# A change to a kernel

A Trainium2 kernel in raw Bass for eight cores. Each change is traced through the code before it is run; then its result is given, and at the end why.

## The inputs

From the reference program:

~~~python
D_MODEL = 1024
BATCH = 8
SEQ = 2048
DEPTH = 4
DEC_BATCH = 128
DEC_SEQ = 4
PAST_LEN = 16384
PAGE_SIZE = 128
W_A = D_MODEL
N_BLK_A = 8
BLK_A = W_A // N_BLK_A
W_B = D_MODEL
CONV_A = 4
CONV_B = 3
LRU_C = 8.0
ALPHA = (2.0 * DEPTH) ** 0.25
BETA = (8.0 * DEPTH) ** -0.25
LN_EPS = 1e-6
N_IN = 2 * W_A + 4 * W_B + 2 * D_MODEL
SPLITS = (W_A, 2 * W_A, 2 * W_A + W_B, 2 * W_A + 2 * W_B, 2 * W_A + 3 * W_B,
          2 * W_A + 4 * W_B, 2 * W_A + 4 * W_B + D_MODEL)
kernel_name = "hybrid_rglru_shortconv_adaln_deepnorm_step"
def setup_inputs(seed: int = 0) -> dict:
    key = jax.random.key(seed)
    ks = jax.random.split(key, 24)
    nrm = jax.random.normal
    f32 = jnp.float32
    a0 = jax.random.uniform(ks[12], (DEPTH, W_A), f32, 0.9, 0.999)
    return {
        "x_prompt": nrm(ks[0], (BATCH, SEQ, D_MODEL), f32),
        "x_sample": nrm(ks[1], (DEC_BATCH, DEC_SEQ, D_MODEL), f32),
        "state_rglru_h": 0.5 * nrm(ks[2], (DEPTH, DEC_BATCH, W_A), f32),
        "state_rglru_conv": nrm(ks[3], (DEPTH, DEC_BATCH, CONV_A - 1, W_A), f32),
        "state_sconv": 0.5 * nrm(ks[4], (DEPTH, DEC_BATCH, CONV_B - 1, W_B), f32),
        "c_prompt": nrm(ks[5], (BATCH, D_MODEL), f32),
        "c_sample": nrm(ks[6], (DEC_BATCH, D_MODEL), f32),
        "w_c": 0.5 * D_MODEL ** -0.5 * nrm(ks[7], (DEPTH, D_MODEL, 3 * D_MODEL), f32),
        "b_c": 0.01 * nrm(ks[8], (DEPTH, 3 * D_MODEL), f32),
        "w_in": D_MODEL ** -0.5 * nrm(ks[9], (DEPTH, D_MODEL, N_IN), f32),
        "conv_a_w": CONV_A ** -0.5 * nrm(ks[10], (DEPTH, CONV_A, W_A), f32),
        "conv_a_b": 0.01 * nrm(ks[11], (DEPTH, W_A), f32),
        "w_r": BLK_A ** -0.5 * nrm(ks[13], (DEPTH, N_BLK_A, BLK_A, BLK_A), f32),
        "b_r": 0.01 * nrm(ks[14], (DEPTH, W_A), f32),
        "w_i": BLK_A ** -0.5 * nrm(ks[15], (DEPTH, N_BLK_A, BLK_A, BLK_A), f32),
        "b_i": 0.01 * nrm(ks[16], (DEPTH, W_A), f32),
        "lru_lambda": jnp.log(a0) - jnp.log1p(-a0),
        "conv_b_w": CONV_B ** -0.5 * nrm(ks[17], (DEPTH, CONV_B, W_B), f32),
        "w_a_out": BETA * W_A ** -0.5 * nrm(ks[18], (DEPTH, W_A, D_MODEL), f32),
        "w_b_out": BETA * W_B ** -0.5 * nrm(ks[19], (DEPTH, W_B, D_MODEL), f32),
        "w_o": BETA * D_MODEL ** -0.5 * nrm(ks[20], (DEPTH, D_MODEL, D_MODEL), f32),
        "ln_g": 1.0 + 0.05 * nrm(ks[21], (DEPTH, D_MODEL), f32),
        "ln_b": 0.01 * nrm(ks[22], (DEPTH, D_MODEL), f32),
    }
~~~

## The kernel

This version passes the check below. Parts that the changes do not touch are left out, as marked.

~~~python
import contextlib
import numpy as np
import concourse.bass as bass
import concourse.mybir as mybir
from concourse.bass_utils import run_bass_kernel_spmd
F32 = mybir.dt.float32
BF16 = mybir.dt.bfloat16
AF = mybir.ActivationFunctionType
ALU = mybir.AluOpType
D = 1024
NCH = 8
DEPTH = 4
NCORES = 8
SEQ = 2048
NSB = 16
ST = 4
ALPHA = (2.0 * DEPTH) ** 0.25
# ... lines 18 to 24 stand in the diff
    def __init__(self, name, solo=False):
        self.name = name
        self.solo = solo
        self.w = None
        self.rs = []
        self.const = False
class Op:
    __slots__ = ("eng", "fn", "deps", "sem", "val", "inc", "cost", "lat", "tbl", "idx", "start", "finish", "dma", "lock", "xfer")
ENGS = ("pe", "act", "dve", "pool", "sp")
SYNC_LAT = 0.08
TBL_SWITCH = 1.3
WINDOW = 100
PRIO_Q = 0.4
HOLD = 8
class Prog:
# ... lines 40 to 48 left out
    def add(self, eng, fn, reads=(), writes=(), dma=None, cost=0.3, lat=0.0, tbl=0, lock=False, xfer=0.0):
# ... lines 50 to 62 left out
        op.cost = cost
        op.lat = lat
# ... lines 65 to 67 left out
        op.dma = dma
        op.lock = lock
        op.xfer = xfer
# ... lines 71 to 76 left out
        else:
            if dma not in self.dsem:
                self.dsem[dma] = self.stack.enter_context(self.nc.semaphore("dsem_" + dma))
                self.dcnt[dma] = 0
            self.dcnt[dma] += 16
            op.sem = self.dsem[dma]
# ... lines 83 to 99 left out
    def schedule(self):
        pend = {e: list(self.q[e]) for e in ENGS}
# ... lines 102 to 180 left out
    def emit(self):
# ... lines 182 to 207 left out
        with nc.Block() as block:
            @block.tensor
            def _(e):
                run("pe", e)
            @block.scalar
            def _(e):
                run("act", e)
            @block.vector
            def _(e):
                run("dve", e)
            @block.gpsimd
            def _(e):
                run("pool", e)
            @block.sync
            def _(e):
# ... lines 223 to 230 left out
def _build(nc, stack):
    P = Prog(nc, stack)
    def dram(name, shape, kind):
        return nc.dram_tensor(name, shape, F32, kind=kind).ap()
# ... lines 235 to 237 left out
    cvec_d = dram("cvec", [17, D], "ExternalInput")
    prm_d = dram("prm", [64, D], "ExternalInput")
    wmain_d = dram("wmain", [DEPTH * UNITS_PER_LAYER, 128, 2048], "ExternalInput")
    wc_d = dram("wc", [DEPTH * 12, 128, 2048], "ExternalInput")
    ident_d = dram("ident", [128, 128], "ExternalInput")
# ... lines 243 to 246 left out
    def sb(name, shape, dt=F32):
        return stack.enter_context(nc.sbuf_tensor(name, shape, dt))
    def grid(name):
        return [[Buf(f"{name}{c}_{n}") for n in range(3)] for c in range(NCH)]
    X = sb("X", [128, NCH, TW])
    HN = sb("HN", [128, NCH, SEQ + 64], BF16)
    YA = sb("YA", [128, NCH, TW], BF16)
    YB = sb("YB", [128, NCH, TW], BF16)
    MG = sb("MG", [128, NCH, 576], BF16)
    XB, YAB, YBB, MGB = grid("X"), grid("YA"), grid("YB"), grid("MG")
    HNB = [[Buf(f"HN{c}_{n}") for n in range(5)] for c in range(NCH)]
    WB = [sb(f"WB{i}", [128, 2048], BF16) for i in range(NWB)]
    WBB = [Buf(f"WB{i}") for i in range(NWB)]
    WG = sb("WG", [128, 2048], BF16)
    WGB = Buf("WG")
    PRM = sb("PRM", [128, NCH, 64])
    PRMB = Buf("PRM")
    SST = sb("SST", [128, NCH, 96])
    SSTB = [Buf(f"SST{c}") for c in range(NCH)]
    PST = sb("PST", [128, DEPTH, NCH, 6])
    PSTB = [[Buf(f"PST{l}_{c}") for c in range(NCH)] for l in range(DEPTH)]
    MOD = sb("MOD", [128, 2, 24, 17])
# ... lines 269 to 271 left out
    SH = sb("SH", [128, DEPTH, NCH])
    S1 = sb("S1", [128, DEPTH, NCH])
    HBR = sb("HBR", [128, DEPTH, NCH])
    HBI = sb("HBI", [128, DEPTH, NCH])
    DERB = Buf("DER")
    IDN = sb("IDN", [128, 128])
    IDNB = Buf("IDN")
    ONES = sb("ONES", [128, 128])
    ONESB = Buf("ONES")
    class Ring:
        def __init__(self, name, n, w, dt=F32):
            t = sb(name, [128, n * w], dt)
            self.t = t
            self.ap = [t[:, i * w:(i + 1) * w] for i in range(n)]
            self.b = [Buf(f"{name}{i}") for i in range(n)]
            self.n = n
            self.k = 0
        def next(self):
            i = self.k
            self.k = (i + 1) % self.n
# ... lines 292 to 298 stand in the diff
        RP[nm, "s"] = Ring("S" + nm, 1 if nm == "TAB" else n, narrow)
    RP["XAb", "p"] = Ring("PXAb", 2, 512, BF16)
    RP["XAb", "s"] = Ring("SXAb", 2, 64, BF16)
    RP["R", "p"] = Ring("PR", 1, 512)
    RP["R", "s"] = Ring("SR", 1, 64)
    RP["G", "s"] = Ring("SG", 2, 64)
    LT = sb("LT", [128, 4 * 512])
    LTA = [LT[:, i * 512:(i + 1) * 512] for i in range(4)]
    LTB = [Buf(f"LT{i}") for i in range(4)]
    lt = {"k": 0, "io": 0}
    def next_lt():
        k = lt["k"]
        lt["k"] = (k + 1) % 4
        return LTA[k], LTB[k]
    def next_io():
        k = lt["io"]
        lt["io"] = 1 - k
        return k, LT[:, k * 1024:(k + 1) * 1024], LTB[2 * k:2 * k + 2]
    STA = sb("STA", [128, 4, 12])
# ... lines 318 to 325 stand in the diff
    AXX = mybir.AxisListType.X
    PS = [stack.enter_context(nc.psum_tensor(f"PS{i}", [128, 1024], F32)) for i in range(4)]
    BANKB = [Buf(f"BANK{i}", True) for i in range(8)]
    psn = {p.name for p in PS}
    def bank(i):
        return PS[i // 2][:, (i % 2) * 512:(i % 2) * 512 + 512]
    state = {"n": 0}
    used = [0, 1, 2, 3]
    held = [0, 0, 0, 0]
    def next_pair(hold=0):
        state["n"] += 1
        n = state["n"]
        k = min((i for i in range(4) if held[i] <= n), key=lambda i: used[i])
        used[k] = n + 4
        held[k] = n + hold
        return k
    def parts(t):
        r = [(t % 2, (t % 2) * 512, 512, "p")]
        if t == 1:
            r.append((2, 1024, 64, "s"))
        return r
    def home(t, kind):
        return (t, t * 512) if kind == "p" else (4, SEQ)
    def spread(base, extra):
        out = []
        for i, x in enumerate(base):
            out += x
            out += extra.get(i, [])
        return out
    NST = 4 * DEPTH
    cast = {}
    for l in range(1, DEPTH):
        us = [l * UNITS_PER_LAYER + i for i in range(1, UNITS_PER_LAYER)]
        if l == 1:
            where = [(2 + i // 16, i % 16 // 2) for i in range(32)] + [(4, i * NCH // 12) for i in range(12)]
        else:
            where = [(4 * l - 3 + i // 11, (i % 11) * NCH // 11) for i in range(44)]
        for u, w in zip(us, where):
            cast.setdefault(w, []).append(("W", u))
    def step(ex, j, *atoms):
        ex[j] = ex.get(j, []) + list(atoms)
    plan = [("IN",), ("H", 0, 0), ("H", 0, 1)]
    plan += [("M", 0, u) for u in (0, 4, 1, 5, 2, 6, 3, 7)]
    plan += [("HE", 0, 0), ("HE", 0, 1), ("RX",)]
    for s in range(NST + 1):
        a, la = s % 4, s // 4
# ... lines 372 to 384 stand in the diff
        l = la + 1
        if l < DEPTH:
            eight = [("M", l, u) for u in (0, 4, 1, 5, 2, 6, 3, 7)]
            if l == 1:
                per = {2: eight}
            else:
                per = {0: eight[:4], 1: eight[4:]}
            per.setdefault(2, []).extend([("M", l, 8), ("M", l, 9)] if l > 1 else [])
            per[3] = [("M", l, 10), ("M", l, 11)] if l > 1 else [("M", l, u) for u in (8, 9, 10, 11)]
            for i, m in enumerate(per.get(a, [])):
                step(ex, i * 5 // 8 if s == 2 else 2 * i + 1, m)
        if s >= 2:
            if ly < DEPTH - 1:
                step(ex, -1, ("LA", y, ly))
                step(ex, 5 if s == 2 else 3, ("LB", y, ly))
            elif y < 2:
                step(ex, -1, ("LN", y, ly))
                step(ex, 5, ("Y", y))
            elif s == NST:
                step(ex, 0, ("E", 2, 0))
                step(ex, 2, ("E", 2, 1))
# ... lines 406 to 424 stand in the diff
            plan += cast.get((s, j), [])
            plan += ex.get(j, [])
        if s > 0:
            plan += [("P3", b, lb, jj) for jj in range(4)]
    plan += [("E", 3, 0), ("E", 3, 1)]
    xsc_d = nc.dram_tensor("xsc", [4, 128, NCH * 512], F32, kind="Internal").ap()
    XSCB = [[Buf(f"XSC{i}_{c}") for c in range(NCH)] for i in range(4)]
    scr_d = nc.dram_tensor("scr", [DEPTH * UNITS_PER_LAYER, 128, 2048], BF16, kind="Internal").ap()
    SCRB = [Buf(f"SCR{i}") for i in range(DEPTH * UNITS_PER_LAYER)]
    def units_of(at):
# ... lines 435 to 440 stand in the diff
            return [(at[1], at[2] * UNITS_PER_LAYER + 25 + 2 * at[3] + (k == "BB"))]
        if k == "P3":
            return [(at[1], at[2] * UNITS_PER_LAYER + 41 + at[3])]
        return []
    def load_unit(dst, dstB, key, t, u, reads=()):
        plain = t is not None and (t > 0 or u >= UNITS_PER_LAYER) and u % UNITS_PER_LAYER > 0
# ... lines 447 to 453 stand in the diff
        else:
            P.add("sp", lambda e: e.dma_start(out=dst[:, :], in_=scr_d[u]), reads=[SCRB[u]], writes=[dstB],
                  dma=f"wh{key}", cost=0.4, lat=2.2, xfer=1.56)
    casts = []
    def cast_unit(u, after):
        k = len(casts)
        rd = [after] + ([SCRB[casts[k - 8]]] if k >= 8 else [])
        P.add("pool", lambda e: e.dma_start(out=scr_d[u], in_=wmain_d[u]), reads=rd, writes=[SCRB[u]],
              dma=f"pc{k % 8}", cost=0.6, lat=2.2, xfer=DMA_US)
        casts.append(u)
# ... lines 464 to 477 stand in the diff
        while ws["load"] < len(seq) and ws["load"] < ws["free"] + NWB:
            j = ws["load"]
            slot = j % NWB
            load_unit(WB[slot], WBB[slot], slot, *seq[j])
            ws["load"] += 1
    def ws_get():
        ws_pump()
        i = ws["get"]
        assert i < ws["load"]
        ws["get"] += 1
        return WB[i % NWB], WBB[i % NWB]
    def ws_release(n=1):
        ws["free"] += n
        ws_pump()
# ... lines 492 to 495 left out
    TBL = {AF.Tanh: 1, AF.Exp: 1, AF.Sqrt: 2, AF.Ln: 3}
    def act(out, in_, func, reads, writes, bias=None, scale=None):
        kw = {}
        nap = 0
        if bias is not None:
            kw["bias"] = bias
            nap += 0 if isinstance(bias, float) else 1
        if scale is not None:
            kw["scale"] = scale
            nap += 0 if isinstance(scale, float) else 1
        cost = (0.05 if in_ps(in_) else 0.093) + 0.093 * nap + fs(out) * 0.000833
        return P.add("act", lambda e: e.activation(out=out, in_=in_, func=func, **kw), reads, writes,
                     cost=cost, lat=0.17, tbl=TBL.get(func, 0))
    def ew(eng, fn, out, ins, reads, writes, ptr=False, rate=0.00104):
        n = fs(out)
        sbuf_ins = sum(1 for a in ins if not in_ps(a))
        if eng == "pool":
            cost, lock = 0.1 + n * (0.00217 if len(ins) > 1 else 0.0009), True
        else:
            fast = len(ins) == 1 and sbuf_ins == 1 and rate < 0.001
            cost = 0.068 + n * rate + (0.06 if ptr else 0.0)
            lock = (len(ins) > 1 and sbuf_ins > 1) or fast
        return P.add(eng, fn, reads, writes, cost=cost, lat=0.16, lock=lock)
    def tt(eng, out, in0, in1, op, reads, writes):
        return ew(eng, lambda e: e.tensor_tensor(out=out, in0=in0, in1=in1, op=op), out, [in0, in1], reads, writes)
    def ts(eng, out, in0, s1, op0, reads, writes):
        return ew(eng, lambda e: e.tensor_scalar(out=out, in0=in0, scalar1=s1, scalar2=None, op0=op0), out, [in0],
                  reads, writes, rate=0.00052)
    def stt(out, in0, scalar, in1, op0, op1, reads, writes):
        return ew("dve", lambda e: e.scalar_tensor_tensor(out=out, in0=in0, scalar=scalar, in1=in1, op0=op0, op1=op1),
                  out, [in0, in1], reads, writes, ptr=not isinstance(scalar, float))
    def cp(eng, out, in_, reads, writes):
        if eng == "act":
            return act(out, in_, AF.Copy, reads, writes)
        return ew(eng, lambda e: e.tensor_copy(out=out, in_=in_), out, [in_], reads, writes,
                  rate=0.00104 if in_ps(in_) else 0.00052)
    def mm_group(out, pairs, reads, writes, per=None):
        def fn(e):
            ins = None
            n = len(pairs)
            for i, (l_, r_) in enumerate(pairs):
                ins = e.matmul(out, l_, r_, start=(i == 0), stop=(i == n - 1))
            return ins
        if per is None:
            per = max(0.0285, 0.0025 + fs(out) / 2400.0)
        return P.add("pe", fn, reads, writes, cost=per * len(pairs), lat=0.25)
# ... lines 542 to 550 left out
    def rows_T(src_ap, nrows, eng="sp", lat=2.2):
        k, io, iob = next_io()
        P.add(eng, lambda e: e.dma_start(out=io[:nrows, :], in_=src_ap), writes=iob, dma=f"io{k}{eng}", cost=0.1, lat=lat,
              xfer=1.6)
        pr = next_pair()
        bb = [BANKB[2 * pr], BANKB[2 * pr + 1]]
        for c in range(NCH):
            transpose(PS[pr][:, c * 128:c * 128 + nrows], io[:nrows, c * 128:(c + 1) * 128], IDN[:nrows, :nrows],
                      reads=iob + [IDNB], writes=[bb[c // 4]])
        return PS[pr], bb
# ... lines 561 to 565 left out
        pst, bb = rows_T(src, r, lat=8.0)
# ... lines 567 to 581 left out
    def rstd(h, eps):
        k = 2 * h
        act(RS[:, k:k + 2, 0:1], MV[:, k:k + 2, 1:2], AF.Sqrt, [STB[h]], [STB[h]], bias=float(eps))
        P.add("dve", lambda e: e.reciprocal(out=RS[:, k:k + 2, 0:1], in_=RS[:, k:k + 2, 0:1]), [STB[h]], [STB[h]],
              cost=0.12, lat=0.16)
# ... lines 587 to 590 left out
    def raw_x(t, tb, sl, sB):
        pr = next_pair()
        bb = [BANKB[2 * pr], BANKB[2 * pr + 1]]
# ... lines 594 to 598 left out
    def entry(t, h):
        slots = []
        for tb in (2 * h, 2 * h + 1):
            if t == 0:
# ... lines 603 to 605 left out
                key = f"st{tb}"
            else:
                k, io, sB = next_io()
                sl = io.rearrange("p (a b) -> p a b", b=512)
                key = f"io{k}"
            src = xp_d[t * 512 + tb * 128:t * 512 + tb * 128 + 128, :].rearrange("r (a b) -> r a b", b=512)
            P.add("act" if t == 0 else "sp", lambda e, sl=sl, src=src: e.dma_start(out=sl, in_=src), reads=[IDNB] + LTB if t == 0 else [], writes=sB, dma=key,
                  cost=0.5, lat=2.2, xfer=1.6)
# ... lines 614 to 653 left out
    ex = {"k": 0}
    exslots = []
    def leave(t, h):
        n, c0 = t % 2, (t % 2) * 512
        l = DEPTH - 1
        if not exslots:
            gt, bt = RP["TZ", "p"], RP["BX", "p"]
            for k, (r, row) in enumerate(((gt, 11), (bt, 12))):
                rowap = prm_d[l * 16 + row:l * 16 + row + 1, :]
                src = bass.AP(rowap.tensor, rowap.offset, [[0, 128], [1, D]])
                P.add("sp", lambda e, r=r, src=src: e.dma_start(out=r.t[:, :], in_=src), writes=r.b, dma=f"gb{k}",
                      cost=0.5, lat=2.2, xfer=1.6)
            for nm in ("XA", "TR", "TI", "A"):
                exslots.append(RP[nm, "p"])
        gt, bt = RP["TZ", "p"], RP["BX", "p"]
        prs = []
        for i in range(2):
            tb = 2 * h + i
            pr = next_pair()
            prs.append(pr)
            for c in range(NCH):
                transpose(PS[pr][:, c * 128:(c + 1) * 128], X[:, c, c0 + tb * 128:c0 + tb * 128 + 128], IDN[:, :],
                          reads=[XB[c][n], IDNB], writes=[BANKB[2 * pr + c // 4]])
            stats([bank(2 * pr + q) for q in range(2)], h, i, [BANKB[2 * pr], BANKB[2 * pr + 1]])
        rstd(h, LN_EPS / (ALPHA * ALPHA))
        for i in range(2):
            tb = 2 * h + i
            pr = prs[i]
            k = ex["k"]
            ex["k"] = (k + 1) % 4
            r = exslots[k]
            o = r.t[:, :]
            act(o, PS[pr][:, :], AF.Identity, [BANKB[2 * pr], BANKB[2 * pr + 1], STB[h]], r.b,
                bias=RS[:, tb, 1:2], scale=RS[:, tb, 0:1])
            tt("dve", o, o, gt.t[:, :], ALU.mult, r.b + gt.b, r.b)
            tt("pool", o, o, bt.t[:, :], ALU.add, r.b + bt.b, r.b)
            r0 = t * 512 + tb * 128
            op = P.add("sp", lambda e, o=o, r0=r0: e.dma_start(out=yp_d[r0:r0 + 128, :], in_=o), reads=r.b,
                       dma=f"ex{k}", cost=0.5, lat=2.2, xfer=1.6)
            P.finals.append(op)
    def load_sst(l):
        pst, bb = rows_T(sst_d[l], 96)
        evict_T(pst, bb, 96, lambda c: SST[:, c:c + 4, :], lambda c: SSTB[c:c + 4])
    def store_rows(nr, src_fn, srcbufs, dst_ap):
        pr = next_pair()
        pst = PS[pr]
        bb = [BANKB[2 * pr], BANKB[2 * pr + 1]]
        for c in range(NCH):
            transpose(pst[:nr, c * 128:(c + 1) * 128], src_fn(c), IDN[:, :], reads=[srcbufs[c], IDNB],
                      writes=[bb[c // 4]])
        k, io, iob = next_io()
        for h in range(2):
            cp("act" if h else "dve", io[:nr, h * 512:(h + 1) * 512], pst[:nr, h * 512:(h + 1) * 512], [bb[h]], [iob[h]])
        op = P.add("sp", lambda e: e.dma_start(out=dst_ap, in_=io[:nr, :]), reads=iob, dma=f"so{k}", cost=0.1, lat=2.2,
                   xfer=1.6)
        P.finals.append(op)
    def store_x(t):
        for (n, c0, W, kind) in parts(t):
            xb = [XB[c][n] for c in range(NCH)]
            if kind == "p":
                for tb in range(4):
                    r0 = t * 512 + tb * 128
                    a0 = c0 + tb * 128
                    store_rows(128, lambda c, a0=a0: X[:, c, a0:a0 + 128], xb, yp_d[r0:r0 + 128, :])
            else:
                store_rows(64, lambda c: X[:, c, c0:c0 + 64], xb, ys_d)
    def inputs():
        P.add("sp", lambda e: e.dma_start(out=IDN[:, :], in_=ident_d), writes=[IDNB], dma="misc", cost=0.1, lat=2.2)
        P.add("pool", lambda e: e.memset(ONES[:, :], 1.0 / D), writes=[ONESB])
        P.add("act", lambda e: e.activation(out=ONES[:, :].bitcast(F32R), in_=ONES[:, :], func=AF.Copy),
              [ONESB], [ONESB])
        P.add("pool", lambda e: e.memset(PST[:, :, :, :], 0.0),
              writes=[PSTB[l][c] for l in range(DEPTH) for c in range(NCH)])
        k, io, iob = next_io()
        P.add("sp", lambda e: e.dma_start(out=io[:17, :], in_=cvec_d), writes=iob, dma="cv", cost=0.1, lat=2.2)
        pst, bb = rows_T(prm_d, 64)
        sc_ = SQF[:17, :, :].rearrange("p a b -> p (a b)")
        act(sc_, io[:17, :], AF.Tanh, iob, SQFB, scale=0.5)
        stt(io[:17, :], sc_, 1.0, io[:17, :], ALU.add, ALU.mult, iob + SQFB, iob)
        evict_T(pst, bb, 64, lambda c: PRM[:, c:c + 4, :], lambda c: [PRMB])
        pr_ = next_pair()
        pb_ = [BANKB[2 * pr_]]
        for c in range(NCH):
            transpose(PS[pr_][:, c * 17:(c + 1) * 17], io[:17, c * 128:(c + 1) * 128], IDN[:17, :17],
                      reads=iob + [IDNB], writes=pb_)
        ts("dve", SCTb[:, :, :], PS[pr_][:, 0:136].rearrange("p (c r) -> p c r", r=17), 0.5, ALU.mult, pb_, [SCTB])
        for l in range(DEPTH):
            def prm_col(i):
                return PRM[:, :, l * 16 + i]
# ... lines 743 to 756 stand in the diff
        pb = [BANKB[2 * pr]]
        j0 = 2 * u
        part, cc0 = j0 // 8, j0 % 8
        for h in range(2):
            mm_group(PS[pr][:, h * 17:(h + 1) * 17],
                     [(wb[:, kc * 256 + h * 128:kc * 256 + (h + 1) * 128], SCTb[:, kc, :]) for kc in range(NCH)],
                     reads=[SCTB, wbB], writes=pb)
        ws_release(1)
        acc = PS[pr][:, 0:34].rearrange("p (c r) -> p c r", r=17)
        bias = bc_last(PRM[:, cc0:cc0 + 2, l * 16 + 13 + part], 17)
        dst = MOD[:, l % 2, j0:j0 + 2, :]
        if part == 0:
            tt("dve", dst, acc, bias, ALU.add, pb + [PRMB], [MODB[l % 2][u]])
        elif part == 1:
            stt(dst, acc, 1.0, bias, ALU.add, ALU.add, pb + [PRMB], [MODB[l % 2][u]])
        else:
            stt(dst, acc, 0.25 / ALPHA, bias, ALU.mult, ALU.add, pb + [PRMB], [MODB[l % 2][u]])
    def modb(l, j):
        return MODB[l % 2][j // 2]
    def ln_stats(n, c0, W, kind, eps):
        pr = next_pair(HOLD)
        b1, b2 = 2 * pr, 2 * pr + 1
        ps1 = bank(b1)[:, 0:W]
        ps2 = bank(b2)[:, 0:W]
        ones = ONES[:, :].bitcast(F32R)
        acc, accB = next_lt()
        for c in range(NCH):
            xs_ = X[:, c, c0:c0 + W]
            if c == 1:
                tt("dve", acc, X[:, 0, c0:c0 + W], xs_, ALU.add, [XB[0][n], XB[1][n]], [accB])
            elif c > 1 and c < NCH - 1:
                tt("dve", acc, acc, xs_, ALU.add, [accB, XB[c][n]], [accB])
# ... lines 789 to 795 stand in the diff
                      reads=[LNRB[r], ONESB], writes=[BANKB[b2]], cost=0.23, lat=0.25)
        xr = LNR[:, 0, :].bitcast(F32R)
        tt("dve", xr, acc, X[:, NCH - 1, c0:c0 + W], ALU.add, [accB, XB[NCH - 1][n]], [LNRB[0]])
        P.add("pe", lambda e: e.matmul(ps1, ones, xr, start=True, stop=True),
              reads=[LNRB[0], ONESB], writes=[BANKB[b1]], cost=0.23, lat=0.25)
        MM, MMB = RP["G", "s"].next() if kind == "s" else next_lt()
        MM = MM[:, 0:W]
        R, RB = RP["R", kind].next()
        act(MM, ps1, AF.Square, [BANKB[b1]], [MMB])
        tt("dve", R, ps2, MM, ALU.subtract, [BANKB[b2], MMB], [RB])
        act(R, R, AF.Ln, [RB], [RB], bias=float(eps), scale=1.0)
        act(R, R, AF.Exp, [RB], [RB], scale=-0.5)
        for c in range(NCH):
            xs_ = X[:, c, c0:c0 + W]
            tt("dve", xs_, xs_, ps1, ALU.subtract, [XB[c][n], BANKB[b1]], [XB[c][n]])
        return R, RB
    def ln_s(eps):
        pr = next_pair(1)
        b1, b2 = 2 * pr, 2 * pr + 1
        ps1, ps2 = bank(b1)[:, 0:64], bank(b2)[:, 0:64]
        ones = ONES[:, :].bitcast(F32R)
        xb = [XB[c][2] for c in range(NCH)]
        xs_ = X[:, :, 1024:1088]
# ... lines 819 to 829 stand in the diff
        act(MM, ps1, AF.Square, [BANKB[b1]], [MMB])
        tt("dve", R, ps2, MM, ALU.subtract, [BANKB[b2], MMB], [RB])
        act(R, R, AF.Ln, [RB], [RB], bias=float(eps), scale=1.0)
        act(R, R, AF.Exp, [RB], [RB], scale=-0.5)
        tt("dve", xs_, xs_, bc_mid(ps1, NCH), ALU.subtract, xb + [BANKB[b1]], xb)
        return R, RB, xs_, xb
    def ln_in_s(l):
        R, RB, xs_, xb = ln_s(LN_EPS)
        t, tB = next_lt()
        t3 = t.rearrange("p (c w) -> p c w", w=64)
        tt("dve", t3, xs_, bc_mid(R, NCH), ALU.mult, xb + [RB], [tB])
        tt("dve", v4(t), v4(t), bc_last(MOD[:, l % 2, 8:16, 1:17], ST), ALU.mult,
           [tB] + [modb(l, 8 + c) for c in range(NCH)], [tB])
        hn = HN[:, :, SEQ:SEQ + 64].rearrange("p c (b t) -> p c b t", t=ST)
        tt("dve", hn, v4(t), bc_last(MOD[:, l % 2, 0:8, 1:17], ST), ALU.add,
           [tB] + [modb(l, c) for c in range(NCH)], [HNB[c][4] for c in range(NCH)])
    def ln_out_s(l):
        R, RB, xs_, xb = ln_s(LN_EPS / (ALPHA * ALPHA))
        tt("dve", xs_, xs_, bc_mid(R, NCH), ALU.mult, xb + [RB], xb)
        tt("dve", xs_, xs_, bc_last(PRM[:, :, l * 16 + 11], 64), ALU.mult, xb + [PRMB], xb)
        tt("dve", xs_, xs_, bc_last(PRM[:, :, l * 16 + 12], 64), ALU.add, xb + [PRMB], xb)
    def ln_in(l, t, n, c0, W):
        R, RB = ln_stats(n, c0, W, "p", LN_EPS)
        for c in range(NCH):
            q, qB = next_lt()
            xs_ = X[:, c, c0:c0 + W]
# ... lines 856 to 858 left out
    def ln_out(l, n, c0, W, kind):
        R, RB = ln_stats(n, c0, W, kind, LN_EPS / (ALPHA * ALPHA))
        for c in range(NCH):
            xs_ = X[:, c, c0:c0 + W]
# ... lines 863 to 865 left out
    def wcol(wb, kc, o):
        return wb[:, kc * 256 + o * 128:kc * 256 + (o + 1) * 128]
    def proj2(wb, wbB, one, two, W):
        pr = next_pair()
        ids = (2 * pr, 2 * pr + 1)
        for o in range(2):
            s_, sB, n, c0 = two if o else one
# ... lines 873 to 875 left out
    def p1_stage1(l, c, t, n, c0, W, kind, wA, w1, w2):
# ... lines 877 to 881 left out
        TZ, TZB = RP["TZ", kind].next()
        BX, BXB = RP["BX", kind].next()
# ... lines 884 to 887 left out
        A, AB = RP["A", kind].next()
# ... lines 889 to 943 left out
        pr = next_pair()
# ... lines 945 to 951 left out
        act(A, TR, AF.Exp, [TRB, DERB], [AB], bias=SH[:, l, c:c + 1], scale=SH[:, l, c:c + 1])
        act(XA, TR, AF.Exp, [TRB, DERB], [XAB], bias=S1[:, l, c:c + 1], scale=S1[:, l, c:c + 1])
        return (l, c, n, c0, W, kind, (TZ, TZB), (XA, XAB), (TR, TRB), (TI, TIB), (A, AB))
    def p1_stage2(cx):
        l, c, n, c0, W, kind, (TZ, TZB), (XA, XAB), (TR, TRB), (TI, TIB), (A, AB) = cx
        act(XA, XA, AF.Sqrt, [XAB], [XAB], bias=0.25, scale=-0.25)
        tt("pool", TI, TI, XA, ALU.mult, [TIB, XAB], [TIB])
        if kind == "p":
            P.add("dve", lambda e: e.tensor_tensor_scan(
                out=TR, data0=A, data1=TI, initial=PST[:, l, c, 0:1], op0=ALU.mult, op1=ALU.add),
                [AB, TIB, PSTB[l][c]], [TRB], cost=0.13 + W * 0.00208, lat=0.16, lock=True)
            cp("pool", PST[:, l, c, 0:1], TR[:, W - 1:W], [TRB], [PSTB[l][c]])
        else:
            S, SB_ = SST, SSTB[c]
            Av, Tv = v3(A, ST), v3(TI, ST)
            h0 = S[:, c, 0:16].rearrange("p (b o) -> p b o", o=1)
            tmpv = v3(XA[:, 0:16], 1)
            tt("dve", tmpv, Av[:, :, 0:1], h0, ALU.mult, [AB, SB_, XAB], [XAB])
            tt("dve", Tv[:, :, 0:1], Tv[:, :, 0:1], tmpv, ALU.add, [TIB, XAB], [TIB])
            P.add("dve", lambda e: e.memset(Av[:, :, 0:1], 0.0), [], [AB], cost=0.1, lat=0.1)
            P.add("dve", lambda e: e.tensor_tensor_scan(
                out=TR, data0=A, data1=TI, initial=0.0, op0=ALU.mult, op1=ALU.add),
                [AB, TIB], [TRB], cost=0.13 + W * 0.00208, lat=0.16, lock=True)
# ... lines 975 to 984 stand in the diff
                for cx in pend[kind]:
                    p1_stage2(cx)
                pend[kind] = []
    m1 = {}
    def mgo(kind):
        return (0, 0) if kind == "p" else (512, 2)
    sq = {}
    def atom_b(t, l, j, second):
        wb, wbB = ws_get()
        y, yB = (YB, YBB) if second else (YA, YAB)
        n, c0, W, kind = parts(t)[0]
        hn, h0_ = home(t, "p")
        (o, oB), (g, gB) = proj2(wb, wbB, (y, yB, n, c0), (HN, HNB, hn, h0_), W)
        T, TB = RP["TAB", kind].next()
        act(T, g, AF.Tanh, [gB], [TB], scale=0.5)
        stt(T, T, 1.0, o, ALU.add, ALU.mult, [TB, oB], [TB])
        if second:
            M, MB = m1.pop(kind)
# ... lines 1003 to 1023 left out
    def atom_p3(t, l, jj):
        wo, woB = ws_get()
        n, c0, W, kind = parts(t)[0]
        pr = next_pair()
        for o in range(2):
            j = 2 * jj + o
            po = bank(2 * pr + o)[:, 0:W]
            pB = BANKB[2 * pr + o]
            mm_group(po, [(wcol(wo, kc, o), MG[:, kc, 0:W]) for kc in range(NCH)],
                     reads=[woB] + [MGB[kc][0] for kc in range(NCH)], writes=[pB])
            xs_ = X[:, j, c0:c0 + W]
            stt(xs_, po, MOD[:, l % 2, 16 + j, 0:1], xs_, ALU.mult, ALU.add,
                [pB, modb(l, 16 + j), XB[j][n]], [XB[j][n]])
        if t == 1:
            if jj == 0:
                sq["o"] = next_pair(5)
            pr = sq["o"]
            pB = BANKB[2 * pr]
            for o in range(2):
                mm_group(bank(2 * pr)[:, (2 * jj + o) * 64:(2 * jj + o) * 64 + 64],
                         [(wcol(wo, kc, o), MG[:, kc, 512:576]) for kc in range(NCH)],
                         reads=[woB] + [MGB[kc][2] for kc in range(NCH)], writes=[pB])
            if jj == 3:
                tq, tqB = next_lt()
                xb = [XB[c][2] for c in range(NCH)]
                xs_ = X[:, :, 1024:1088]
                tt("dve", v4(tq), v4(bank(2 * pr)), bc_last(MOD[:, l % 2, 16:24, 1:17], ST), ALU.mult,
                   [pB] + [modb(l, 16 + j) for j in range(NCH)], [tqB])
                tt("dve", xs_, xs_, tq.rearrange("p (c w) -> p c w", w=64), ALU.add, [tqB] + xb, xb)
        ws_release(1)
    def gate_weights(t, l):
        load_unit(WG, WGB, "g", 0, l * UNITS_PER_LAYER)
    lastw = [IDNB]
    for at in plan:
        k = at[0]
        if k == "IN":
            inputs()
        elif k == "W":
            cast_unit(at[1], lastw[0])
        elif k == "XL":
            get_x(at[1], at[2])
        elif k == "X":
            load_x(at[1])
        elif k == "Y":
            store_x(at[1])
        elif k == "M":
            mod_unit(at[1], at[2])
# ... lines 1071 to 1078 stand in the diff
            atom_b(at[1], at[2], at[3], True)
        elif k == "P3":
# ... lines 1081 to 1086 stand in the diff
        elif k == "XS":
            load_xs()
        elif k == "H":
            entry(at[1], at[2])
        elif k == "HE":
            entry_evict(at[1], at[2], hs[at[1], at[2]])
        elif k == "E":
            leave(at[1], at[2])
        elif k in ("LN", "LA", "LB"):
            for (n, c0, W, kind) in parts(at[1]):
                if kind == "s":
                    if k != "LB":
                        ln_out_s(at[2])
                    if k != "LA" and at[2] < DEPTH - 1:
                        ln_in_s(at[2] + 1)
                    continue
                if k != "LB":
# ... lines 1104 to 1110 stand in the diff
        elif k == "SO":
            l_ = at[1]
            store_rows(96, lambda c: SST[:, c, :], SSTB, sso_d[l_])
        elif k == "PO":
            l_ = at[1]
            store_rows(6, lambda c: PST[:, l_, c, :], PSTB[l_], pst_d[l_])
    est = P.schedule()
    print(f"[kernel] scheduled: est {est:.0f} us, ops={P.nops}")
    P.emit()
# ... lines 1120 to 1122 left out
def _pack_weights(w_c, w_in, w_r, w_i, w_a_out, w_b_out, w_o):
    wmain = np.empty((DEPTH * UNITS_PER_LAYER, 128, 2048), np.float32)
    wc = np.empty((DEPTH * 12, 128, 2048), np.float32)
    ar = np.arange(128)
    for l in range(DEPTH):
        base = l * UNITS_PER_LAYER
# ... lines 1129 to 1134 left out
        for c in range(8):
            cc = c * 128 + ar
# ... lines 1137 to 1139 left out
        for j in range(8):
            jj = j * 128 + ar
# ... lines 1142 to 1154 left out
def kernel(x_prompt, x_sample, state_rglru_h, state_rglru_conv, state_sconv, c_prompt, c_sample,
# ... lines 1156 to 1196 left out
    R = res.results
# ... lines 1198 to 1207 left out
~~~

## The check

Each version is built for the chip and then run in the instruction-level simulator with its race detector on. The run must end, and the outputs must be finite and agree with the reference within bounds. A version can fail by a data race, a semaphore race, a deadlock, NaN or inf, wrong values, a read of memory that it has not written, or a refusal by the build. The simulator fills memory that was never written with NaN and refuses most reads of bytes that still belong to an earlier tile.

## Change 1, to the kernel above

~~~diff
--- before.py
+++ after.py
@@ -18,7 +18,7 @@
 LN_EPS = 1e-6
 UNITS_PER_LAYER = 45
 TW = 1088
-NWB = 6
+NWB = 7
 DMA_US = 3.3
 class Buf:
     __slots__ = ("name", "w", "rs", "const", "solo")
@@ -292,7 +292,7 @@
             return self.ap[i], self.b[i]
     RP = {}
     for nm, n in (("AX", 2), ("TZ", 2), ("BX", 2), ("TBZ", 2), ("XA", 2), ("TR", 2), ("TI", 2), ("A", 2), ("CB", 1),
-                  ("TAB", 3)):
+                  ("TAB", 2)):
         wide = 516 if nm in ("AX", "CB") else 512
         narrow = {"AX": 112, "CB": 96, "TAB": 128}.get(nm, 64)
         RP[nm, "p"] = Ring("P" + nm, n, wide)
@@ -318,8 +318,8 @@
     MV = sb("MV", [128, 4, 2])
     RS = sb("RS", [128, 4, 2])
     STB = [Buf(f"ST{i}") for i in range(2)]
-    LNR = sb("LNR", [128, 2, 512])
-    LNRB = [Buf(f"LNR{i}") for i in range(2)]
+    LNR = sb("LNR", [128, 1, 512])
+    LNRB = [Buf("LNR0")]
     SQF = sb("SQF", [128, 2, 512])
     SQFB = [Buf(f"SQF{i}") for i in range(2)]
     F32R = mybir.dt.float32r
@@ -372,13 +372,14 @@
         b, lb = (s - 1) % 4, (s - 1) // 4
         y, ly = (s - 2) % 4, (s - 2) // 4
         ex = {}
-        if s < 3:
+        if s == 0:
+            step(ex, 0, ("H", 1, 0))
+            step(ex, 4 // 2 - 1, ("HE", 1, 0), ("H", 1, 1))
+            step(ex, 4 - 1, ("HE", 1, 1), ("XS",), ("LN0",))
+        elif s < 3:
             step(ex, 0, ("H", s + 1, 0))
             step(ex, 2, ("HE", s + 1, 0), ("H", s + 1, 1))
             step(ex, 4, ("HE", s + 1, 1))
-        if s == 0:
-            step(ex, 4, ("XS",), ("LN0",))
-            pass
         if s == 1:
             for i in range(4):
                 step(ex, i + 1, ("M", 0, 8 + i))
@@ -406,19 +407,25 @@
         if s > 2 and lb == 0:
             step(ex, 6, ("X", b))
         elif s > 2:
-            for c in range(NCH):
+            for c in range(0, NCH, 2):
                 step(ex, c, ("XL", b, c))
         if a == 0 and la < DEPTH:
-            step(ex, 6, ("SL", la))
+            step(ex, 1 if la == 0 else 6, ("SL", la))
         if a == 2:
             step(ex, 6, ("SO", la))
+        if s > 0 and s % 4 == 1 and la < DEPTH - 1:
+            step(ex, 0, ("DR", la + 1))
         if a == 0 and s > 0:
             step(ex, 4, ("PO", la - 1))
         if a == 0 and la < DEPTH:
             plan += [("G", a, la)]
         plan += ex.get(-1, [])
         for j in range(NCH):
-            if s < NST:
+            if s == 0:
+                plan += [("A", 0, 0, j)] if j < 4 else [("A2", 0, j)]
+            elif s == 1:
+                plan += [("A", 1, 0, j)] if j < 4 else []
+            elif s < NST:
                 plan += [("A", a, la, j)]
             if s > 0:
                 plan += [("BA", b, lb, j), ("BB", b, lb, j)]
@@ -435,6 +442,8 @@
         k = at[0]
         if k == "M":
             return [(None, at[1] * 12 + at[2])]
+        if k == "A2":
+            return [(0, at[1] * UNITS_PER_LAYER + 1 + 3 * at[2] + i) for i in range(3)]
         if k == "A":
             return [(at[1], at[2] * UNITS_PER_LAYER + 1 + 3 * at[3] + i) for i in range(3)]
         if k in ("BA", "BB"):
@@ -447,7 +456,7 @@
         if not plain:
             srcd = wc_d[u] if t is None else wmain_d[u]
             P.add("pool", lambda e: e.dma_start(out=dst[:, :], in_=srcd), reads=reads, writes=[dstB],
-                  dma=f"wb{key}", cost=0.6, lat=2.2, xfer=DMA_US)
+                  dma=f"wb{key}", cost=0.6, lat=4.5, xfer=DMA_US)
             if t == 0 and u % UNITS_PER_LAYER > 0:
                 P.add("sp", lambda e: e.dma_start(out=scr_d[u], in_=dst[:, :]), reads=[dstB], writes=[SCRB[u]],
                       dma=f"ws{key}", cost=0.4, lat=2.2, xfer=1.56)
@@ -464,14 +473,18 @@
     lastx = {}
     def put_x(t, c):
         n, c0 = t % 2, (t % 2) * 512
-        P.add("sp", lambda e: e.dma_start(out=xsc_d[t][:, c * 512:(c + 1) * 512], in_=X[:, c, c0:c0 + 512]),
-              reads=[XB[c][n]] + ([XSCB[lastx[c]][c]] if c in lastx else []), writes=[XSCB[t][c]], dma=f"xp{c}",
-              cost=0.2, lat=2.2, xfer=0.8)
+        cc = (c, c + 1)
+        P.add("pool", lambda e: e.dma_start(out=xsc_d[t][:, c * 512:c * 512 + 1024].rearrange("p (c w) -> p c w", w=512),
+                                            in_=X[:, c:c + 2, c0:c0 + 512]),
+              reads=[XB[k][n] for k in cc] + ([XSCB[lastx[c]][c]] if c in lastx else []), writes=[XSCB[t][k] for k in cc],
+              dma=f"xp{c}", cost=0.6, lat=3.0, xfer=1.6)
         lastx[c] = t
     def get_x(t, c):
         n, c0 = t % 2, (t % 2) * 512
-        P.add("sp", lambda e: e.dma_start(out=X[:, c, c0:c0 + 512], in_=xsc_d[t][:, c * 512:(c + 1) * 512]),
-              reads=[XSCB[t][c]], writes=[XB[c][n]], dma=f"xg{c}", cost=0.2, lat=4.0, xfer=0.8)
+        cc = (c, c + 1)
+        P.add("pool", lambda e: e.dma_start(out=X[:, c:c + 2, c0:c0 + 512],
+                                            in_=xsc_d[t][:, c * 512:c * 512 + 1024].rearrange("p (c w) -> p c w", w=512)),
+              reads=[XSCB[t][k] for k in cc], writes=[XB[k][n] for k in cc], dma=f"xg{c}", cost=0.6, lat=4.0, xfer=1.6)
     seq = [u for at in plan for u in units_of(at)]
     ws = {"load": 0, "get": 0, "free": 0}
     def ws_pump():
@@ -743,14 +756,15 @@
             act(S1[:, l, :], prm_col(7), AF.Exp, [PRMB], [DERB], scale=-1.0)
         for l in range(DEPTH):
             act(S1[:, l, :], S1[:, l, :], AF.Ln, [DERB], [DERB], bias=1.0)
-        for l in range(DEPTH):
-            ts("dve", SH[:, l, :], S1[:, l, :], -4.0, ALU.mult, [DERB], [DERB])
-            ts("dve", S1[:, l, :], S1[:, l, :], -8.0, ALU.mult, [DERB], [DERB])
-            ts("dve", HBR[:, l, :], PRM[:, :, l * 16 + 5], 0.5, ALU.mult, [PRMB], [DERB])
-            ts("dve", HBI[:, l, :], PRM[:, :, l * 16 + 6], 0.5, ALU.mult, [PRMB], [DERB])
-            ts("dve", PRM[:, :, l * 16 + 15], PRM[:, :, l * 16 + 15], 0.25 / ALPHA, ALU.mult, [PRMB], [PRMB])
+        derive(0)
         for b in [PRMB, DERB, IDNB, ONESB, SCTB]:
             b.const = True
+    def derive(l):
+        ts("dve", SH[:, l, :], S1[:, l, :], -4.0, ALU.mult, [DERB], [DERB])
+        ts("dve", S1[:, l, :], S1[:, l, :], -8.0, ALU.mult, [DERB], [DERB])
+        ts("dve", HBR[:, l, :], PRM[:, :, l * 16 + 5], 0.5, ALU.mult, [PRMB], [DERB])
+        ts("dve", HBI[:, l, :], PRM[:, :, l * 16 + 6], 0.5, ALU.mult, [PRMB], [DERB])
+        ts("dve", PRM[:, :, l * 16 + 15], PRM[:, :, l * 16 + 15], 0.25 / ALPHA, ALU.mult, [PRMB], [PRMB])
     def mod_unit(l, u):
         wb, wbB = ws_get()
         pr = next_pair()
@@ -789,7 +803,7 @@
             k = c % 2
             act(SQF[:, k, :], xs_, AF.Square, [XB[c][n]], [SQFB[k]])
             if k == 1:
-                r = (c // 2) % 2
+                r = 0
                 sq = LNR[:, r, :].bitcast(F32R)
                 tt("dve", sq, SQF[:, 0, :], SQF[:, 1, :], ALU.add, SQFB, [LNRB[r]])
                 P.add("pe", lambda e, c=c, sq=sq: e.matmul(ps2, ones, sq, start=(c == 1), stop=(c == NCH - 1)),
@@ -819,11 +833,11 @@
         sq = SQF[:, 0, :].rearrange("p (c w) -> p c w", w=64)
         act(sq, xs_, AF.Square, xb, [SQFB[0]])
         for v_, vB, ps, b, k in ((xs_, xb, ps1, b1, 0), (sq, [SQFB[0]], ps2, b2, 1)):
-            m1_, m_ = SQF[:, 1, k * 64:k * 64 + 64], LNR[:, k, 0:64].bitcast(F32R)
+            m1_, m_ = SQF[:, 1, k * 64:k * 64 + 64], LNR[:, 0, k * 64:k * 64 + 64].bitcast(F32R)
             P.add("dve", lambda e, m1_=m1_, v_=v_: e.reduce_sum(out=m1_, in_=v_.rearrange("p c w -> p w c"), axis=AXX),
                   vB, [SQFB[1]], cost=0.6, lat=0.16)
-            cp("dve", m_, m1_, [SQFB[1]], [LNRB[k]])
-            P.add("pe", lambda e, m_=m_, ps=ps: e.matmul(ps, ones, m_, start=True, stop=True), reads=[LNRB[k], ONESB],
+            cp("dve", m_, m1_, [SQFB[1]], [LNRB[0]])
+            P.add("pe", lambda e, m_=m_, ps=ps: e.matmul(ps, ones, m_, start=True, stop=True), reads=[LNRB[0], ONESB],
                   writes=[BANKB[b]], cost=0.11, lat=0.25)
         MM, MMB = RP["G", "s"].next()
         R, RB = RP["R", "s"].next()
@@ -975,10 +989,11 @@
             cp("pool", h0, v3(TR, ST)[:, :, ST - 1:ST], [TRB], [SB_])
         tt("pool", YA[:, c, c0:c0 + W], TR, TZ, ALU.mult, [TRB, TZB], [YAB[c][n]])
     pend = {"p": [], "s": []}
-    def atom_a(t, l, c):
+    def atom_a(tiles, l, c):
         wA, w1, w2 = ws_get(), ws_get(), ws_get()
-        for (n, c0, W, kind) in parts(t):
-            pend[kind].append(p1_stage1(l, c, t, n, c0, W, kind, wA, w1, w2))
+        for t in tiles:
+            for (n, c0, W, kind) in parts(t):
+                pend[kind].append(p1_stage1(l, c, t, n, c0, W, kind, wA, w1, w2))
         ws_release(3)
         if len(pend["p"]) == 2:
             for kind in ("p", "s"):
@@ -1071,8 +1086,11 @@
         elif k == "G":
             gate_weights(at[1], at[2])
         elif k == "A":
-            atom_a(at[1], at[2], at[3])
+            atom_a((at[1],), at[2], at[3])
             lastw[0] = YBB[at[3]][at[1] % 2]
+        elif k == "A2":
+            atom_a((0, 1), at[1], at[2])
+            lastw[0] = YBB[at[2]][0]
         elif k == "BA":
             atom_b(at[1], at[2], at[3], False)
         elif k == "BB":
@@ -1081,6 +1099,8 @@
             atom_p3(at[1], at[2], at[3])
         elif k == "LN0":
             ln_in_s(0)
+        elif k == "DR":
+            derive(at[1])
         elif k == "RX":
             for tb, sl, sB in raw:
                 raw_x(0, tb, sl, sB)
@@ -1104,7 +1124,7 @@
                     ln_out(at[2], n, c0, W, kind)
                 if k != "LA" and at[2] < DEPTH - 1:
                     ln_in(at[2] + 1, at[1], n, c0, W)
-                    for c_ in range(NCH):
+                    for c_ in range(0, NCH, 2):
                         put_x(at[1], c_)
         elif k == "SL":
             load_sst(at[1])
~~~

### Trace

1. The diff, hunk by hunk.
- `NWB` 6 to 7: one more `WB` tile and semaphores `wb6`, `wh6`, `ws6`.
- `TAB` ring 3 to 2 (wide kind).
- `LNR` [128,2,512] to [128,1,512], one `LNRB`.
- Plan at s = 0: H/HE of tile 1, `XS`, `LN0` move earlier.
- `XL` every second c; `SL` of layer 0 at step 1; new `DR` atoms; `A2` atoms at s = 0, half of `A` at s = 1.
- `units_of` gains `A2`; `lat` 4.5 is only a cost.
- `put_x`/`get_x` move two chunks per DMA, on the pool queue; semaphores `xp{c}`, `xg{c}` for even c.
- `derive(l)` split out, only `derive(0)` before `const` is set.
- `r = 0` in `ln_stats`; `ln_s` uses two 64-wide halves of `LNR[:,0]`.
- `atom_a` takes a list of tiles; dispatch for `A2` and `DR`; `put_x` called for even c.

2. Space. `WB6` adds 2048 × 2 = 4096 B per partition. `TAB` gives back 512 × 4 = 2048 B and `LNR` 512 × 4 = 2048 B. The net is 0 B. The `x` semaphores fall from 16 to 8 while three are added, so that count falls too.

3. Weight ring. Slot is `j % NWB`, and the pump loads while `load < free + 7`. `A2` takes three units and releases three, which fits. At s = 0, `seq` holds for j = 0..3 the units 1+3j.. under tile 0, then for j = 4..7 the same formula with tile 0 from the `A2` line. `ws_get` order equals plan order. Does anyone read a scratch unit not yet written? `A2` passes t = 0, so `load_unit` still stores to `scr_d[u]` under `SCRB[u]`; tile 1 reads j = 0..3 at s = 1, tile 2 reads all at s = 2. Every reader follows its writer.

4. `TAB` with two slots. `BA` takes one T, which `m1` may hold until `BB`; `BB` takes the other. The next `BA` reuses slot 0 under its Buf, after the `BB` that popped it. At most two are live.

5. `LNR`. In `ln_stats`, c = 1, 3, 5, 7 each write `LNR[:,0]` on DVE and read it on PE with `LNRB[0]` on both sides; `xr` then writes the same tile under `LNRB[0]`. The next write waits for the previous matmul. In `ln_s`, k = 0 and 1 write columns 0..63 and 64..127 under the same Buf. The writes still go through the `F32R` bitcast, so the matmul operands are as before. It only serialises.

6. Pairs in `atom_a`. At s = 0: j = 0 leaves one entry in `pend["p"]`, j = 1 makes two and flushes; j = 2, 3 likewise. At j = 4, `A2` appends (t=0,p), (t=1,p), (t=1,s): p reaches 2 and both kinds flush, with s holding one. At j = 7 the same. At s = 1, j = 0 gives p = 1, s = 1; j = 1 flushes two of each. Nothing is left pending. The rings `TZ`, `BX`, `XA`, `TR`, `TI`, `A` have two slots, matching two p entries.

7. Recurrence order. For c = 4 the two entries share `PST[:, l, c, 0:1]`. `p1_stage2` runs in list order: tile 0 scans, the pool copies `TR[:, W-1:W]` to `PST` under `PSTB`, then tile 1's scan reads `PSTB`. The scan therefore starts from tile 0's last state. Stage 1 of tile 1 also follows stage 1 of tile 0 in the code.

8. Inputs of `A2`. The j = 4 atom reads `HN` of tile 1, its sample part, and `SST`. `HE` 1,0 is at step 1, `HE` 1,1, `XS` and `LN0` at step 3, `SL` at step 1; `ex[j]` follows atom j, so all precede j = 4. `LN0` needs `MOD` units 0..7 of layer 0, which the plan's head already made. All producers come first.

9. `SL` now sits after `H` 1,1 and before `HE` 1,1. Its `rows_T` takes an `io` slot that `entry` just filled. Is the slot still needed by `HE`? The body of `entry` is left out in part and that of `entry_evict` whole. One printed line bears on it: at the start, `RX` comes after both `HE` of tile 0 and calls `raw_x(0, tb, sl, sB)` on the slots, so the slots are still raw then, and the argument `hs[...]` points to something normalised kept elsewhere. If tile 1 is treated like tile 0 here, the `io` slot is dead once `H` has been traced, and `sB` orders the overwriting DMA after the readers traced before it. This is an inference, not a closed line.

10. `derive` after `const`. `DR` l runs at s = 1, 5, 9 for l = 1, 2, 3. First readers: `SH`, `S1`, `HBR`, `HBI` of layer 1 at s = 4; column 15 of layer 1 by `mod_unit` u = 8..11 at s = 3, of layer 2 at s = 6, of layer 3 at s = 10. Each is later in the plan. The natural question is whether a write to a `const` Buf goes unordered. The flag's handling is left out; readers of `DERB` in the passing code come after the flag and need the writer, so the read-after-write edge must survive it. If only reader lists are dropped, an earlier reader could run beside `derive(1)`, but that reader uses layer 0 columns and the write uses layer 1 columns: disjoint bytes. Interleaved strided operands already coexist in `ln_out_s`, which writes `X[:, :, 1024:1088]` across every chunk. `S1` has had its `Ln` for all layers in `inputs`, and `derive(0)` waits for that through `DERB` before later DVE work chained to it. Column 15 is scaled once per layer. No wrong factor appears.

11. `put_x`/`get_x`. c = 0, 2, 4, 6 cover chunks (0,1)..(6,7). The DRAM side, columns c·512..c·512+1024 viewed as p, 2, 512, matches `X[:, c:c+2, c0:c0+512]`; partition stays dim 0, dtype float32 on both sides, legal from the pool queue. All Bufs of both chunks are listed, and the previous `xp{c}` transfer is awaited through `lastx`. For `xg{c}`, the Trainium skill's DMA page warns that two DMAs in flight on one semaphore can meet each other's wait. Tile b's get writes the half of X that the tile before last vacated and waits on its `put_x`; the code names no direct edge between successive gets. Their spacing is a whole stage, with P3 and the LN of the earlier tile between. The structure per key is the same as with single chunks, and fewer keys exist. A small risk remains.

12. Deadlock. Moving DMAs to the pool can only hold later pool work behind a waiting DMA; the lists come from one dependency-ordered schedule, so no cycle is visible.

13. Weighing. No certain fault appears. The riskiest accesses are the `io` slot reused by `SL` before `HE` 1,1, closed by `RX` reading raw slots after `HE`, and the late `derive` writes, closed by disjoint layer columns and plan order. The forecast is a pass, with some doubt for the unseen lines.

Verdict before the run: it passes the check (chance of passing: 70 in 100).

### Result

The version failed with a semaphore race.

~~~text
SemaphoreRace: DVE (I-31359) waits for semaphore $153 dsem_xg4 >= 160, which can be met by Pool (I-35564) (incremented it to 160) and also by Pool (I-35794) (incremented it to 176): on hardware the wait may pass after either.
~~~

## Trying a fix

Step 11 found it. In the message, DVE I-31359 waits on `dsem_xg4`: 160 is the tenth get (s = 14, tile 1, `XB[4][1]`), 176 the eleventh (s = 15, tile 2, `XB[4][0]`). Keying by `n` leaves successive increments ordered by the same half's Bufs.

~~~diff
--- before.py
+++ after.py
@@ -485,5 +485,5 @@
         P.add("pool", lambda e: e.dma_start(out=X[:, c:c + 2, c0:c0 + 512],
                                             in_=xsc_d[t][:, c * 512:c * 512 + 1024].rearrange("p (c w) -> p c w", w=512)),
-              reads=[XSCB[t][k] for k in cc], writes=[XB[k][n] for k in cc], dma=f"xg{c}", cost=0.6, lat=4.0, xfer=1.6)
+              reads=[XSCB[t][k] for k in cc], writes=[XB[k][n] for k in cc], dma=f"xg{c}_{n}", cost=0.6, lat=4.0, xfer=1.6)
     seq = [u for at in plan for u in units_of(at)]
     ws = {"load": 0, "get": 0, "free": 0}
~~~

On each new semaphore the next get overwrites the same half of `X`, so it follows the readers that waited for the previous get. Puts already chain through `lastx`. Four semaphores are added: eight gets, four puts and three for `WB6` make 15, against 16 before the change. No SBUF is added. The remaining doubt is a fault that this race hid, chiefly `SL` reusing an `io` slot before `HE` of tile 1. Chance of passing: 77 in 100.

The patched version passed the check.

The run confirms that keying by `n` passes the whole check; the patched version was not run on a chip. It cures the fault: each increment now follows the earlier waits of its own half, with no wait added between halves. It gives up four of the eight semaphores saved on `x` transfers, and keeps the pool queue and paired chunks. The doubt about `SL` brought no failure. The check reported no race on any other key. The match of 160 and 176 to the tenth and eleventh gets counts the printed `XL` atoms; the body of `load_x`, and the lines of `add` that turn listed Bufs into waits, are left out.

## Why change 1 failed

An increment that a wait did not count is safe when ordered after that wait, or after the increments it counted; this is settled from the check's tools. Here the eleventh get's increment is ordered after neither the DVE wait nor the tenth get's increment. Before the change the fetches shared the `sp` queue with `wh` weight loads, which likely ordered them through freed `WB` slots. By the Trainium skill's DMA page, a chip could pass the wait on partial counts if two fetches overlap, and read stale data.

The trace in hindsight. Step 11 was at the right place and dismissed it. It cited the shared-semaphore warning, saw "no direct edge between successive gets", then took "Their spacing is a whole stage" as protection; spacing orders nothing. `n = t % 2` alternates, so the Bufs written for tiles 1 and 2 are disjoint. `put_x` carries an explicit chain through `lastx`; `get_x` has none.

"The structure per key is the same" ignored the change of queue. "waits on its `put_x`" is also false at s = 15 and 16: tiles 0 and 1 of layer 3 leave through `LN` and `Y`, and no put is planned. Step 13 then left the risk out of its riskiest accesses. It also calls the `SL` reuse "closed", though step 9 had only inferred it from tile 0, whose slots in `entry` carry `st` keys and not `io` keys. Recounted, the figures of steps 2 and 3 hold.

To carry over. Where DMAs reuse one semaphore, above all when they move to another queue, check that each increment is ordered after the earlier waits that do not count it, or after the increments that those waits count, by some chain of dependencies. If alternate transfers write different halves, the lists of the buffers they write do not by themselves give such an edge.
